# A change to a kernel

A Trainium2 kernel in raw Bass. Each change is traced through the code before it is run; then its result is given, and at the end why.

## The inputs

From the reference program:

~~~python
D_MODEL = 1024
BATCH = 1
SEQ = 256
DEPTH = 2
DEC_BATCH = 8
DEC_SEQ = 1
PAST_LEN = 2048
PAGE_SIZE = 128
MIX_WIDTH = D_MODEL
HG_WIDTH = MIX_WIDTH // 2
HG_HEADS = 4
HG_DK = HG_WIDTH // HG_HEADS
HG_DV = HG_DK
POOL_WIDTH = MIX_WIDTH - HG_WIDTH
POOL_WINDOWS = (2, 4, 8, 16)
POOL_GROUPS = len(POOL_WINDOWS)
POOL_GROUP_W = POOL_WIDTH // POOL_GROUPS
POOL_BUF = max(POOL_WINDOWS) - 1
IN_WIDTH = 4 * HG_WIDTH + POOL_WIDTH
CHUNK = 64
D_FF = 2816
N_EXPERTS = 8
TOP_K = 2
D_FF_E = 1408
N_DENSE = (DEPTH + 1) // 2
N_MOE = DEPTH // 2
EPS = 1e-6
kernel_name = "hgrn2_pool_hybrid_decoder_step"
_drawn_inputs = setup_inputs
def setup_inputs(seed: int = 0) -> dict:
    key = jax.random.key(seed)
    ks = jax.random.split(key, 24)
    f32 = jnp.float32
    def nrm(k, shape, scale):
        return jax.random.normal(k, shape, f32) * scale
    return {
        "x_prompt": nrm(ks[0], (BATCH, SEQ, D_MODEL), 1.0),
        "x_sample": nrm(ks[1], (DEC_BATCH, DEC_SEQ, D_MODEL), 1.0),
        "state_hgrn": nrm(ks[2], (DEPTH, DEC_BATCH, HG_HEADS, HG_DK, HG_DV), 0.5),
        "state_pool": nrm(ks[3], (DEPTH, DEC_BATCH, POOL_BUF, POOL_WIDTH), 1.0),
        "lb_logits": nrm(ks[4], (DEPTH, HG_WIDTH), 0.5),
        "norm_mix": 1.0 + nrm(ks[5], (DEPTH, D_MODEL), 0.02),
        "w_in": nrm(ks[6], (DEPTH, D_MODEL, IN_WIDTH), D_MODEL ** -0.5),
        "w_o": nrm(ks[7], (DEPTH, MIX_WIDTH, D_MODEL), MIX_WIDTH ** -0.5),
        "hg_norm": 1.0 + nrm(ks[8], (DEPTH, HG_WIDTH), 0.02),
        "pool_w": nrm(ks[9], (DEPTH, POOL_GROUPS, POOL_GROUP_W, POOL_GROUP_W), POOL_GROUP_W ** -0.5),
        "pool_scale": 1.0 + nrm(ks[10], (DEPTH, POOL_WIDTH), 0.1),
        "norm_ffn": 1.0 + nrm(ks[11], (DEPTH, D_MODEL), 0.02),
        "ffn_w_gate": nrm(ks[12], (N_DENSE, D_MODEL, D_FF), D_MODEL ** -0.5),
        "ffn_w_up": nrm(ks[13], (N_DENSE, D_MODEL, D_FF), D_MODEL ** -0.5),
        "ffn_w_down": nrm(ks[14], (N_DENSE, D_FF, D_MODEL), D_FF ** -0.5),
        "router": nrm(ks[15], (N_MOE, D_MODEL, N_EXPERTS), D_MODEL ** -0.5),
        "moe_w_gate": nrm(ks[16], (N_MOE, N_EXPERTS, D_MODEL, D_FF_E), D_MODEL ** -0.5),
        "moe_w_up": nrm(ks[17], (N_MOE, N_EXPERTS, D_MODEL, D_FF_E), D_MODEL ** -0.5),
        "moe_w_down": nrm(ks[18], (N_MOE, N_EXPERTS, D_FF_E, D_MODEL), D_FF_E ** -0.5),
        "norm_final": 1.0 + nrm(ks[19], (D_MODEL,), 0.02),
    }
def setup_inputs(seed=0):
    import zlib
    import numpy as np
    out = dict(_drawn_inputs(seed))
    spreads = {}
    factors = {'hg_norm': 4.005, 'norm_final': 8.009, 'norm_ffn': 3.549}
    for name, (base, spread) in spreads.items():
        noise = np.random.default_rng([zlib.crc32(name.encode()), seed]).standard_normal(out[name].shape)
        drawn = base * np.exp(spread * noise) if base else spread * noise
        out[name] = __import__('jax').numpy.asarray(drawn.astype(out[name].dtype))
    for name, factor in factors.items():
        out[name] = (out[name] * factor).astype(out[name].dtype)
    return out
~~~

## The kernel

This version passes the check below. Parts that the changes do not touch are left out, as marked.

~~~python
import concourse.bass as bass
from concourse import mybir
from contextlib import ExitStack
D_MODEL = 1024
SEQ = 256
DEC = 8
DEPTH = 2
T = SEQ + DEC
KT = D_MODEL // 128
HEADS = 4
HG_WIDTH = HEADS * 128
IN_WIDTH = 5 * HG_WIDTH
POOL_BUF = 15
WINDOWS = (2, 4, 8, 16)
D_FF = 2816
FT = D_FF // 128
N_EXPERTS = 8
D_FF_E = 1408
FE = D_FF_E // 128
EPS = 1e-6
CAP = 128
SEG = 128
ROWS = T // 3
TOKEN_TILES = ((0, ROWS), (ROWS, ROWS), (2 * ROWS, ROWS))
LAST_PROMPT = SEQ - 2 * ROWS
LEVELS = (1, 2, 4, 8, 16, 32, 64)
PAD = 16
C_IDENT, C_ONES, C_BEFORE, C_IOTA = 0, 128, 256, 384
# ... lines 29 to 32 left out
C_COLS = C_LOWER + N_EXPERTS * N_EXPERTS
V_MIX, V_FFN, V_FINAL, V_LB, V_HG, V_POOL = 0, 16, 32, 40, 48, 56
V_COLS = 64
RING = 4
PASSES = []
# ... lines 38 to 42 left out
PASS = {p[0]: p for p in PASSES}
GROUPS = (0, 1, 3, 2, 4)
IN0 = [PASS["in0"][1], PASS["in1"][1]]
# ... lines 46 to 54 left out
def build_program(nc, a, o):
# ... lines 56 to 61 left out
    ds = bass.ds
    ctx = ExitStack()
    with ctx:
        def sb(name, shape, dt=f32):
            return ctx.enter_context(nc.sbuf_tensor("sb_" + name, shape, dt))
        def sem(name):
            return ctx.enter_context(nc.semaphore(name))
        consts = sb("consts", [128, C_COLS])
        ident = consts[:, C_IDENT:C_IDENT + 128]
        ones = consts[:, C_ONES:C_ONES + 128]
        before = consts[:, C_BEFORE:C_BEFORE + 128]
        iota = consts[:, C_IOTA:C_IOTA + 128]
        corr = consts[:, C_CORR:C_CORR + 4 * PAD].rearrange("p (g t) -> p g t", g=4)
# ... lines 75 to 81 stand in the diff
        eps = sb("eps", [128, 1])
        root = sb("root", [128, T])
        rstd = sb("rstd", [128, T])
        pool_w = sb("pool_w", [128, 4, 128])
        sample_kq = sb("sample_kq", [128, HEADS, DEC])
        sample_o = sb("sample_o", [128, HEADS, DEC])
        raw = [sb(f"raw{i}", [128, FE, 128]) for i in range(RING)]
        w_hi = [sb(f"w_hi{i}", [128, FE, 128], f32r) for i in range(RING)]
        w_lo = [sb(f"w_lo{i}", [128, FE, 128], f32r) for i in range(RING)]
        router = sb("router", [128, KT, N_EXPERTS])
        logits = sb("logits", [128, 3, N_EXPERTS])
        rank = sb("rank", [128, 3, N_EXPERTS])
        first = sb("first", [128, 3, N_EXPERTS])
# ... lines 95 to 110 left out
        def at(name, shape, offset, dt=f32):
            size = 4
            for n in shape[1:]:
                size *= n
            assert arena_base + offset + size <= arena_end, (name, arena_base + offset + size - arena_end)
            return nc.alloc_sbuf_tensor_at("at_" + name, shape, dt, offset=arena_base + offset)
        act_hi = at("act_hi", [128, KT, T], 0, f32r)
        act_lo = at("act_lo", [128, KT, T], 8448, f32r)
# ... lines 119 to 122 left out
        state = at("state", [128, DEC, HEADS, 128], 16896)
        proj = at("proj", [128, 4, HEADS, T], 33280)
        mix_hi = at("mix_hi", [128, KT, T], 50176, f32r)
        mix_lo = at("mix_lo", [128, KT, T], 58624, f32r)
        up = at("up", [128, 4, PAD + T], 67072)
# ... lines 128 to 139 left out
        pool_past = at("pool_past", [DEC * POOL_BUF, HG_WIDTH], 119680)
        segments = at("segments", [128, HEADS, SEQ], 109440)
        hg_tmp = at("hg_tmp", [128, HEADS, T], 80512)
        new_state = at("new_state", [128, HEADS, 128], 117632)
# ... lines 144 to 150 stand in the diff
        gate_act = [at(f"gate_act{i}", [128, T], 95552 + 1056 * i) for i in range(2)]
        up_in = [at(f"up_in{i}", [128, T], 97664 + 1056 * i) for i in range(2)]
# ... lines 153 to 172 left out
        square_f = at("square_f", [128, KT, T], 90880)
        scaled_f = at("scaled_f", [128, KT, T], 99328)
# ... lines 175 to 187 stand in the diff
        g_gated = sem("g_gated"); logf_done = sem("logf_done"); decay_done = sem("decay_done"); segments_set = sem("segments_set")
        scores_zeroed = sem("scores_zeroed"); diff_done = sem("diff_done"); diff_exp = sem("diff_exp"); sided_done = sem("sided_done")
# ... lines 190 to 192 left out
        state_decayed = sem("state_decayed"); v_spread = sem("v_spread"); state_done = sem("state_done"); state_out = sem("state_out")
# ... lines 194 to 204 left out
        router_in = sem("router_in"); logits_zeroed = sem("logits_zeroed"); routed = sem("routed"); route = sem("route"); route_exp = sem("route_exp")
# ... lines 206 to 214 left out
        y_hi_done = sem("y_hi_done"); y_lo_done = sem("y_lo_done"); scattered = sem("scattered")
        all_in = sem("all_in"); all_w = sem("all_w"); all_spread = sem("all_spread"); all_col = sem("all_col")
# ... lines 217 to 235 stand in the diff
                eng.wait_ge(bank_read, DN0 + 2 * kt + 2)
        TURN = [("gate", 1, k) for k in range(KT)] + [("down", 0, k) for k in range(FE)] + [("up", 1, k) for k in range(KT)]
        SIDE = slice(288, 288 + HEADS * DEC)
# ... lines 239 to 246 stand in the diff
            return j % RING if turn is None else (j + RING) % RAW_RING
        def wait_raw(eng, j, turn):
            if turn is None:
                eng.wait_ge(head_full[j % RING], 16 * (j // RING + 1))
            else:
                eng.wait_ge(moe_full[raw_slot(j, turn)], 16 * (TURN_UNITS // RAW_RING * turn + j // RAW_RING + 1))
# ... lines 253 to 264 stand in the diff
                        sp.wait_ge(lo_done, n0 + 4 * it + s - 3)
# ... lines 266 to 274 stand in the diff
                            load(it, s)
                else:
                    with sp.Fori(first, units // RING) as it:
                        for s in range(RING):
# ... lines 279 to 290 stand in the diff
                slot_n = raw_slot(j, turn)
                if turn is None and j < RING:
                    sp.wait_ge(lo_done, LAST_UNIT - RING + j + 1)
                elif turn is None:
                    sp.wait_ge(moe_lo, u - RING + 1)
                elif turn == 0 and j < RAW_RING - RING:
                    sp.wait_ge(packed_lo, 16)
# ... lines 298 to 302 left out
                src = w[ds(e, 1), 128 * k:128 * (k + 1), :].rearrange("a p n -> p (a n)")
                dst = raw_e[slot_n][:, :, :].rearrange("p a b -> p (a b)")[:, 0:src.shape[1]]
# ... lines 305 to 326 left out
            for i, (t0, rows) in enumerate(TOKEN_TILES):
                sp.wait_ge(y_left, i + 1)
                sp.wait_ge(y_right, i + 1)
                prompt = min(rows, SEQ - t0)
                sp.dma_start(o["y_prompt"][0, t0:t0 + prompt, :], y_rows[0:prompt, i, :]).then_inc(y_out, 16)
            sp.dma_start(o["y_sample"][:, 0, :], y_rows[LAST_PROMPT:ROWS, 2, :]).then_inc(y_out, 16)
# ... lines 333 to 349 stand in the diff
                for kt in range(KT):
# ... lines 351 to 361 stand in the diff
                gp.memset(segments[:, :, :].rearrange("p h (s t) -> p (h s) t", t=SEG)[:, :, 0:1], 0.0).then_inc(segments_set, 1)
                gp.wait_ge(forget_done, 4 * (L + 1))
                gp.tensor_scalar(keys[:, :, :], proj[:, 1, :, :], -1.0, 1.0, ALU.mult, ALU.add).then_inc(keys_done, 1)
                if L:
                    gp.wait_ge(final_out, 16 * L)
# ... lines 367 to 373 left out
                for j, half in enumerate(LEVELS + (SEG,)):
# ... lines 375 to 380 left out
                    width = 2 * half if half < SEG else half
# ... lines 382 to 392 left out
                version, out = ((1, square_w), (3, square_m))[L]
                for b in range(DEC):
                    if b:
                        square_tile(version, out, b - 1)
                    if b == DEC - 1:
                        square_tile(version, out, KT - 1)
                    gp.wait_ge(outer_done, 8 * L + b + 1)
# ... lines 400 to 412 stand in the diff
                            gp.wait_ge(ffn_hi_done, 2 * it + i + 1)
                            at_ft = ds(2 * it + i, 1)
                            gp.tensor_tensor(ffn_lo[:, at_ft, :].rearrange("p a t -> p (a t)"), gate_act[i][:, :],
                                             ffn_hi[:, at_ft, :].rearrange("p a t -> p (a t)").bitcast(f32), ALU.subtract).then_inc(ffn_lo_done, 1)
                    square_x(2, square)
# ... lines 418 to 437 stand in the diff
                    act.wait_ge(unit_used, n - 3)
                act.activation(w_hi[s][:, 0:kts, :], raw[s][:, 0:kts, :], ACT.Copy).then_inc(hi_done, 1)
            def weight_pass(name, body, unroll=False, peel=False):
                i = [p[0] for p in PASSES].index(name)
                _, n0, units, kts = PASSES[i]
                its = units // RING
                def step(it, last):
                    for s in range(RING):
                        n = n0 + 4 * it + s
                        if s == 0 and name[:3] == "out" and it == 0:
                            pass
                        elif s == 0:
                            split(3, n0 // 4 + it, n + 3, kts, guard=not (n0 == 0 and isinstance(it, int) and it == 0))
                        elif not last:
                            split(s - 1, n0 // 4 + it + 1, n + 3, kts)
                        elif i + 1 < len(PASSES):
                            split(s - 1, PASSES[i + 1][1] // 4, PASSES[i + 1][1] + s - 1, PASSES[i + 1][3])
                        if body:
# ... lines 456 to 464 stand in the diff
                if unroll:
                    for it in range(first, its - 1):
                        step(it, False)
                else:
                    with act.Fori(first, its - 1) as it:
                        step(it, False)
                step(its - 1, True)
            def scale_x(version, kt):
                col = (V_MIX, V_FFN, V_MIX + KT)[version]
                wait_x(act, version, kt)
                tile = lambda t: t[:, kt, :] if isinstance(kt, int) else t[:, ds(kt, 1), :].rearrange("p a t -> p (a t)")
                gain = vecs[:, col + kt:col + kt + 1] if isinstance(kt, int) else vecs[:, ds(col + kt, 1)]
                act.activation(tile(act_hi), tile(xT), ACT.Copy, scale=gain).then_inc(norm_hi, 1)
            def inverse_root(nth, b=4):
                act.wait_ge(summed, nth + 1)
# ... lines 480 to 494 stand in the diff
                    if (it, s) == (2, 0):
                        act.wait_ge(bank_read, IN0[L] + 8)
                        act.activation(proj[:, 1, :, :], proj[:, 1, :, :], ACT.Sigmoid).then_inc(sig_done, 1)
                    if (it, s) == (2, 2):
                        act.wait_ge(forget_done, 4 * (L + 1))
                        act.activation(logf[:, :, :], proj[:, 1, :, 0:SEQ], ACT.Ln).then_inc(logf_done, 1)
# ... lines 501 to 506 left out
                def exp_level(j):
                    half = (LEVELS + (SEG,))[j]
# ... lines 509 to 516 left out
                def put(i):
                    act.wait_ge(scored, 17 * L + i + 1)
                    src = bank[4 + i % 4][:, :].rearrange("p (h t) -> p h t", h=HEADS)
# ... lines 520 to 523 left out
                    half = LEVELS[i // 2 - 1]
# ... lines 525 to 706 left out
            for i, (_, rows) in enumerate(TOKEN_TILES):
                b, c = NORM_SUMS[i]
                act.activation(root[0:rows, i:i + 1], bank[b][0:rows, c:c + 1], ACT.Sqrt, scale=1.0 / D_MODEL, bias=eps[0:rows, :]).then_inc(rms_done, 1)
            act.wait_ge(rms_inverted, 3)
            for i, (_, rows) in enumerate(TOKEN_TILES):
                act.wait_ge(turned, i + 1)
# ... lines 713 to 744 stand in the diff
            def weight_pass(name, body, unroll=False):
                i = [p[0] for p in PASSES].index(name)
                _, n0, units, kts = PASSES[i]
                its = units // RING
                def step(it, last):
                    for s in range(RING):
                        n = n0 + 4 * it + s
                        if s == 0 and name[:3] == "out" and it == 0:
                            pass
                        elif s == 0:
                            split(3, n + 3, kts)
                        elif not last:
                            split(s - 1, n + 3, kts)
                        elif i + 1 < len(PASSES):
# ... lines 759 to 765 stand in the diff
                        step(it, False)
                else:
                    with dve.Fori(0, its - 1) as it:
                        step(it, False)
                step(its - 1, True)
            def scale_x(version, kt):
                col = (V_MIX, V_FFN, V_MIX + KT)[version]
                dve.wait_ge(norm_hi, KT * version + kt + 1)
# ... lines 774 to 796 stand in the diff
                        dve.tensor_tensor(proj[:, 0, :, :], proj[:, 0, :, :], sig[:, :, :], ALU.mult).then_inc(q_gated, 1)
                    if (it, s) == (2, 1):
                        dve.wait_ge(lb_step, 11)
# ... lines 800 to 810 left out
                def side(j):
                    half = (LEVELS + (SEG,))[j]
# ... lines 813 to 822 left out
                    dve.tensor_tensor(z[:, :, :, 0:half], e[:, :, :, 0:half], k[:, :, :, 0:half], ALU.mult).then_inc(sided_done, 1)
                    dve.wait_ge(diff_exp, 16 * L + 2 * j + 2)
                    dve.tensor_tensor(z[:, :, :, half:], e[:, :, :, half:], q[:, :, :, half:], ALU.mult).then_inc(sided_done, 1)
                def take(i):
                    dve.wait_ge(scored, 17 * L + i + 1)
                    src = bank[4 + i % 4][:, :].rearrange("p (h t) -> p h t", h=HEADS)
# ... lines 829 to 834 stand in the diff
                def scale_heads(src, tok):
                    for h in range(HEADS):
                        dve.scalar_tensor_tensor(hg_tmp[:, h, tok], src[:, h, :], vecs[:, V_HG + 4 * L + h:V_HG + 4 * L + h + 1],
                                                 proj[:, 3, h, tok], ALU.mult, ALU.mult).then_inc(hgo_scaled, 1)
# ... lines 839 to 843 left out
                src, dst = up, win_a
                for j in range(4):
# ... lines 846 to 853 left out
                    src, dst = dst, (win_b if dst is win_a else win_a)
# ... lines 855 to 1088 left out
            for i, (_, rows) in enumerate(TOKEN_TILES):
                dve.wait_ge(rms_done, i + 2)
                dve.reciprocal(rstd_tok[0:rows, i:i + 1], root[0:rows, i:i + 1]).then_inc(rms_inverted, 1)
            dve.wait_ge(rms_inverted, 3)
            for i, (_, rows) in enumerate(TOKEN_TILES):
                dve.wait_ge(turned, 3 + i + 1)
# ... lines 1095 to 1130 stand in the diff
                            mm = pe.matmul(out[:, 0:T], w_lo[s][:, k, :], hi[:, c, :], start=False,
                                           stop=(c == halves * kts - 1))
                        mm.then_inc(unit_used, 1)
                        if between:
                            between(it, s)
                first = part[0]
# ... lines 1137 to 1150 stand in the diff
                        pe.wait_ge(scores_put, 5 * L + 1)
                    elif i >= 4:
# ... lines 1153 to 1180 left out
                def between(it, s):
                    if (it, s) in PE_LEVELS:
                        score_level(PE_LEVELS[(it, s)])
                def sample_head(h):
                    pe.wait_ge(state_decayed, 4 * L + h + 1)
                    for b in range(DEC):
                        c = SIDE.start + DEC * h + b
# ... lines 1188 to 1198 stand in the diff
                    for h in range(HEADS):
                        mm = pe.transpose(bank[i][:, 128 * h:128 * (h + 1)], v[:, h, SEG * i:SEG * (i + 1)], ident)
                    mm.then_inc(v_turned, 1)
                pe.wait_ge(tables_in, 16)
                pe.wait_ge(past_in, 16 * (L + 1))
                rows = DEC * POOL_BUF
# ... lines 1205 to 1451 left out
            def sum_token_squares(i, kt):
                t0, rows = TOKEN_TILES[i]
# ... lines 1454 to 1470 left out
def constants():
    import numpy as np
    c = np.zeros((128, C_COLS), np.float32)
    i = np.arange(128)
    c[:, C_IDENT:C_IDENT + 128] = np.eye(128)
    c[:, C_ONES:C_ONES + 128] = 1.0
    c[:, C_BEFORE:C_BEFORE + 128] = i[:, None] < i[None, :]
    c[:, C_IOTA:C_IOTA + 128] = i[None, :]
    c[:, C_MASK:C_MASK + 128] = np.eye(128)
    for n, half in enumerate(LEVELS):
        s, t = i[:, None], i[None, :]
        pair = (s // (2 * half) == t // (2 * half)) & (s % (2 * half) < half) & (t % (2 * half) >= half)
        c[:, C_MASK + 128 * (n + 1):C_MASK + 128 * (n + 2)] = pair
    for g, w in enumerate(WINDOWS):
        t = np.arange(PAD)
        c[:, C_CORR + g * PAD:C_CORR + (g + 1) * PAD] = w / np.minimum(t + 1, w).astype(np.float32)
        for b in range(DEC):
            c[POOL_BUF * b + POOL_BUF + 1 - w:POOL_BUF * (b + 1), C_PICK + g * DEC + b] = 1.0
# ... lines 1489 to 1509 stand in the diff
~~~

## The check

Each version is built for the chip and then run in the instruction-level simulator with its race detector on. The run must end, and the outputs must be finite and agree with the reference within bounds. A version can fail by a data race, a semaphore race, a deadlock, NaN or inf, wrong values, a read of memory that it has not written, or a refusal by the build. The simulator fills memory that was never written with NaN and refuses most reads of bytes that still belong to an earlier tile.

## Change 1, to the kernel above

~~~diff
--- before.py
+++ after.py
@@ -75,7 +75,6 @@
         pick = consts[:, C_PICK:C_PICK + 4 * DEC].rearrange("p (g b) -> p g b", g=4)
         xT = sb("xT", [128, KT, T])
         vecs = sb("vecs", [128, V_COLS])
-        vec_rows = sb("vec_rows", [V_COLS, 128])
         lbound = sb("lbound", [128, DEPTH, HEADS])
         lspan = sb("lspan", [128, DEPTH, HEADS])
         lb_tmp = sb("lb_tmp", [128, 4, HEADS])
@@ -144,7 +143,6 @@
         pool_tail = at("pool_tail", [POOL_BUF + DEC, HG_WIDTH], 119680)
         square_w = at("square_w", [128, KT, T], 71552)
         square = at("square", [128, KT, T], 84736)
-        x_rows = at("x_rows", [128, 3, D_MODEL], 97152)
         ffn_hi = at("ffn_hi", [128, FT, T], 33280, f32r)
         ffn_lo = at("ffn_lo", [128, FT, T], 56512, f32r)
         gate_in = [at(f"gate_in{i}", [128, T], 93440 + 1056 * i) for i in range(2)]
@@ -175,13 +173,14 @@
         y_rows = at("y_rows", [128, 3, D_MODEL], 107776)
         h_saved = nc.dram_tensor("h_saved", (128, KT * T), f32).ap()
         bank = [ctx.enter_context(nc.psum_tensor(f"bank{i}", [128, 512], f32)) for i in range(8)]
-        consts_in = sem("consts_in"); tables_in = sem("tables_in"); vecs_in = sem("vecs_in"); x_in = sem("x_in")
+        consts_in = sem("consts_in"); tables_in = sem("tables_in"); vecs_in = sem("vecs_in")
+        x_in = [sem(f"x_in{i}") for i in range(KT // 2)]
         state_in = sem("state_in"); past_in = sem("past_in"); pool_w_in = sem("pool_w_in")
         raw_full = [sem(f"raw_full{i}") for i in range(RING)]
         hi_done = sem("hi_done"); lo_done = sem("lo_done"); unit_used = sem("unit_used"); bank_read = sem("bank_read")
-        vecs_turned = sem("vecs_turned"); vecs_ready = sem("vecs_ready"); lb_step = sem("lb_step"); lb_exp = sem("lb_exp")
+        lb_step = sem("lb_step"); lb_exp = sem("lb_exp")
         eps_set = sem("eps_set")
-        x_turned = sem("x_turned"); x_loaded = sem("x_loaded")
+        x_squared = sem("x_squared")
         squared = sem("squared"); norm_hi = sem("norm_hi"); norm_lo = sem("norm_lo"); summed = sem("summed")
         rooted = sem("rooted"); rstd_done = sem("rstd_done")
         sig_done = sem("sig_done"); q_gated = sem("q_gated"); forget_done = sem("forget_done"); keys_done = sem("keys_done")
@@ -217,19 +216,11 @@
         all_over = sem("all_over"); all_up = sem("all_up"); all_silu = sem("all_silu"); all_act = sem("all_act"); all_down = sem("all_down"); all_added = sem("all_added")
         def unit_source(name, it, s):
             layer = int(name[-1])
-            if name[:2] == "in":
-                w, col = a["w_in"][layer], ds(GROUPS[it] * 512 + s * 128, 128)
-            elif name[:3] == "out":
-                w, col = a["w_o"][layer], ds(it * 512 + s * 128, 128)
-            elif name[:6] == "ffn_up":
-                w, col = (a["ffn_w_gate"], a["ffn_w_up"])[s % 2][0], ds(it * 256 + (s // 2) * 128, 128)
-            else:
-                half = s % 2
-                w, col = a["ffn_w_down"][0, half * D_FF_E:(half + 1) * D_FF_E, :], ds(it * 256 + (s // 2) * 128, 128)
-            return w[:, col].rearrange("(k p) n -> p k n", p=128)
+            units = {"in": a["in_units"], "out": a["out_units"], "ffn_up": a["up_units"], "ffn_down": a["down_units"]}[name[:-1]][layer]
+            return units[ds(RING * it + s, 1)].rearrange("a p k n -> p (a k) n")
         def wait_x(eng, version, kt):
             if version == 0:
-                eng.wait_ge(x_loaded, kt + 1)
+                eng.wait_ge(x_in[kt // 2], 16)
             elif version in (1, 3):
                 eng.wait_ge(bank_read, WO0[(version - 1) // 2] + kt + 1)
             else:
@@ -239,8 +230,10 @@
         HG_SUMS = ((5, slice(0, HEADS * SEG), slice(0, SEG)), (6, slice(0, HEADS * DEC), slice(SEQ, T)), (4, slice(0, HEADS * SEG), slice(SEG, SEQ)))
         PIECES = ((0, 512), (512, 512), (1024, 384))
         CHOSEN, GAP, HALVED, ROUTED = 8, 16, 24, 27
-        SQUARED = [0] + [KT + n * (2 * KT - 1) for n in range(4)]
+        SQUARED = [0] + [4 + n * (2 * KT - 1) for n in range(4)]
         NORM_SUMS = ((3, 0), (4, 0), (4, 1))
+        def in_bank(layer, it, s):
+            return s + RING if layer == 0 and it == 1 else s
         def gather_bank(n):
             return n if n < 4 else 6 + n % 2
         def raw_slot(j, turn):
@@ -253,12 +246,11 @@
         block = ctx.enter_context(nc.Block())
         @block.sync
         def _(sp):
-            sp.dma_start(consts[:, 0:C_BEFORE], a["consts"][:, 0:C_BEFORE]).then_inc(consts_in, 16)
-            for row, name, src in ((V_MIX, "norm_mix", "l (k p) -> (l k) p"), (V_FFN, "norm_ffn", "l (k p) -> (l k) p"),
-                                   (V_FINAL, "norm_final", "(k p) -> k p"), (V_LB, "lb_logits", "l (k p) -> (l k) p"),
-                                   (V_HG, "hg_norm", "l (k p) -> (l k) p"), (V_POOL, "pool_scale", "l (k p) -> (l k) p")):
-                view = a[name].rearrange(src, p=128)
-                sp.dma_start(vec_rows[row:row + view.shape[0], :], view).then_inc(vecs_in, 16)
+            for i in range(KT // 2):
+                sp.dma_start(xT[:, 2 * i:2 * i + 2, :], a["x_cols"][:, 2 * i:2 * i + 2, :]).then_inc(x_in[i], 16)
+            def load_state(layer):
+                for i in range(4):
+                    sp.dma_start(state[:, 2 * i:2 * i + 2, :, :], a["state_cols"][layer, :, 2 * i:2 * i + 2, :, :]).then_inc(state_in, 16)
             for name, n0, units, kts in PASSES:
                 def load(it, s, check=True):
                     if check:
@@ -266,9 +258,18 @@
                     sp.dma_start(raw[s][:, 0:kts, :], unit_source(name, it, s)).then_inc(raw_full[s], 16)
                 first = 0
                 if n0 == 0:
+                    load(0, 1, check=False)
+                    sp.dma_start(consts[:, 0:C_BEFORE], a["consts"][:, 0:C_BEFORE]).then_inc(consts_in, 16)
+                    load(0, 2, check=False)
+                    load(0, 3, check=False)
                     for s in range(RING):
-                        load(0, s, check=False)
-                    first = 1
+                        load(1, s)
+                    load_state(0)
+                    sp.dma_start(consts[:, C_BEFORE:], a["consts"][:, C_BEFORE:]).then_inc(tables_in, 16)
+                    sp.dma_start(pool_past[:, :], a["state_pool"][0].rearrange("b r c -> (b r) c")).then_inc(past_in, 16)
+                    sp.dma_start(pool_w[:, :, :], a["pool_w_cols"][0]).then_inc(pool_w_in, 16)
+                    sp.dma_start(router[:, :, :], a["router_cols"]).then_inc(router_in, 16)
+                    first = 2
                 if name[:2] == "in":
                     for it in range(first, units // RING):
                         for s in range(RING):
@@ -279,12 +280,10 @@
                             load(it, s)
                 if name == "ffn_up0":
                     sp.wait_ge(state_out, 16)
-                    for i in range(4):
-                        sp.dma_start(state[:, 2 * i:2 * i + 2, :, :].rearrange("k b h v -> k (b h) v"),
-                                     a["state_hgrn"][1, 2 * i:2 * i + 2].rearrange("b h k v -> k (b h) v")).then_inc(state_in, 16)
+                    load_state(1)
                     sp.wait_ge(pool_mapped, 4)
                     sp.wait_ge(tail_out, 32)
-                    sp.dma_start(pool_w[:, :, :], a["pool_w"][1].rearrange("g c d -> c g d")).then_inc(pool_w_in, 16)
+                    sp.dma_start(pool_w[:, :, :], a["pool_w_cols"][1]).then_inc(pool_w_in, 16)
                     sp.dma_start(pool_past[:, :], a["state_pool"][1].rearrange("b r c -> (b r) c")).then_inc(past_in, 16)
             def load_e(j, e, kind, k, turn=None):
                 u = j if turn is None else HEAD_UNITS + TURN_UNITS * turn + j
@@ -333,17 +332,22 @@
             sp.wait_ge(y_out, 16 * 4)
         @block.gpsimd
         def _(gp):
-            gp.dma_start(o["new_pool_sample"][:, :, 0:POOL_BUF - 1, :], a["state_pool"][:, :, 1:POOL_BUF, :]).then_inc(shift_out, 16)
             gp.memset(eps[:, :], EPS).then_inc(eps_set, 1)
             gp.memset(logits[:, :, :], 0.0).then_inc(logits_zeroed, 1)
+            for n, (to, of, width, squares, sums) in enumerate(((0, 2, 2, 2, 0), (4, 6, 2, 4, 0), (0, 4, 2, 4, 2), (0, 1, 1, 4, 3))):
+                gp.wait_ge(x_squared, squares)
+                if sums:
+                    gp.wait_ge(squared, sums)
+                gp.tensor_tensor(square[:, to:to + width, :], square[:, to:to + width, :], square[:, of:of + width, :], ALU.add).then_inc(squared, 1)
+            gp.dma_start(o["new_pool_sample"][:, :, 0:POOL_BUF - 1, :], a["state_pool"][:, :, 1:POOL_BUF, :]).then_inc(shift_out, 16)
             def square_tile(version, out, kt):
-                if version and kt == 0:
+                if kt == 0:
                     gp.wait_ge(summed, version)
                 wait_x(gp, version, kt)
                 n = SQUARED[version] + 2 * kt
-                dst = out[:, kt, :] if version == 0 or kt == 0 else out[:, 1 + kt % 2, :]
+                dst = out[:, kt, :] if kt == 0 else out[:, 1 + kt % 2, :]
                 gp.tensor_tensor(dst, xT[:, kt, :], xT[:, kt, :], ALU.mult).then_inc(squared, 1)
-                if version and kt:
+                if kt:
                     gp.wait_ge(squared, n)
                     gp.tensor_tensor(out[:, 0, :], out[:, 0, :], dst, ALU.add).then_inc(squared, 1)
             def square_x(version, out):
@@ -351,11 +355,8 @@
                     square_tile(version, out, kt)
             for layer in range(DEPTH):
                 L = layer
-                if layer == 0:
-                    square_x(0, square)
                 gp.wait_ge(unit_used, IN0[L] + 1)
                 gp.memset(up[:, :, 0:PAD], 0.0).then_inc(pads_zeroed, 1)
-                gp.wait_ge(x_loaded, KT)
                 gp.memset(scores[:, :, :, :], 0.0).then_inc(scores_zeroed, 1)
                 gp.memset(segments[:, :, :], 1.0).then_inc(segments_set, 1)
                 gp.wait_ge(segments_set, 2 * L + 1)
@@ -400,13 +401,12 @@
                     gp.wait_ge(state_decayed, 4 * (L + 1))
                     gp.tensor_tensor(state[:, b, :, :], outer[:, b % 2, :, :], state[:, b, :, :], ALU.add).then_inc(state_done, 1)
                 gp.wait_ge(state_done, 8 * (L + 1))
-                gp.dma_start(o["new_hgrn_sample"][layer].rearrange("b h k v -> k (b h) v"),
-                             state[:, :, :, :].rearrange("k b h v -> k (b h) v")).then_inc(state_out, 16)
+                gp.dma_start(o["new_hgrn_sample"][layer], state[:, :, :, :]).then_inc(state_out, 16)
                 gp.wait_ge(tail_copied, L + 1)
                 gp.dma_start(o["new_pool_prompt"][layer, 0], pool_tail[0:POOL_BUF, :]).then_inc(tail_out, 16)
                 gp.dma_start(o["new_pool_sample"][layer, :, POOL_BUF - 1, :], pool_tail[POOL_BUF:, :]).then_inc(tail_out, 16)
                 gp.wait_ge(final_copied, L + 1)
-                gp.dma_start(o["new_hgrn_prompt"][layer, 0].rearrange("h k v -> k h v"), new_state[:, :, :]).then_inc(final_out, 16)
+                gp.dma_start(o["new_hgrn_prompt"][layer], new_state[:, :, :]).then_inc(final_out, 16)
                 if layer == 0:
                     with gp.Fori(0, FT // 2) as it:
                         for i in range(2):
@@ -418,20 +418,8 @@
             gp.wait_ge(shift_out, 16)
         @block.scalar
         def _(act):
-            for i in range(2):
-                act.dma_start(x_rows[0:ROWS, i, :], a["x_prompt"][0, ROWS * i:ROWS * (i + 1), :]).then_inc(x_in, 16)
-            act.dma_start(x_rows[0:LAST_PROMPT, 2, :], a["x_prompt"][0, 2 * ROWS:SEQ, :]).then_inc(x_in, 16)
-            act.dma_start(x_rows[LAST_PROMPT:ROWS, 2, :], a["x_sample"][:, 0, :]).then_inc(x_in, 16)
-            act.wait_ge(x_in, 64)
-            act.dma_start(consts[:, C_BEFORE:], a["consts"][:, C_BEFORE:]).then_inc(tables_in, 16)
-            act.dma_start(pool_past[:, :], a["state_pool"][0].rearrange("b r c -> (b r) c")).then_inc(past_in, 16)
-            act.dma_start(pool_w[:, :, :], a["pool_w"][0].rearrange("g c d -> c g d")).then_inc(pool_w_in, 16)
-            for i in range(4):
-                act.dma_start(state[:, 2 * i:2 * i + 2, :, :].rearrange("k b h v -> k (b h) v"),
-                              a["state_hgrn"][0, 2 * i:2 * i + 2].rearrange("b h k v -> k (b h) v")).then_inc(state_in, 16)
-            act.dma_start(router[:, :, :], a["router"][0].rearrange("(k p) e -> p k e", p=128)).then_inc(router_in, 16)
-            act.wait_ge(lb_step, 3)
-            act.activation(lb_tmp[:, 1:3, :], lb_tmp[:, 1:3, :], ACT.Exp).then_inc(lb_exp, 1)
+            act.dma_start(vecs[:, :], a["vecs"]).then_inc(vecs_in, 16)
+            act.dma_start(raw[0][:, 0:KT, :], unit_source("in0", 0, 0)).then_inc(raw_full[0], 16)
             def split(s, k, n, kts, guard=True):
                 act.wait_ge(raw_full[s], 16 * (k + 1))
                 if guard:
@@ -456,9 +444,16 @@
                             body(it, s)
                 first = 0
                 if n0 == 0:
-                    for s in range(3):
+                    act.wait_ge(vecs_in, 16)
+                    for kt in range(2):
+                        scale_x(0, kt)
+                    split(0, 0, 0, kts, guard=False)
+                    for kt in range(2, KT):
+                        scale_x(0, kt)
+                    for s in range(1, 3):
                         split(s, 0, s, kts, guard=False)
-                    inverse_root(0)
+                        for i in range(2 * s - 2, 2 * s):
+                            act.activation(square[:, 2 * i:2 * i + 2, :], xT[:, 2 * i:2 * i + 2, :], ACT.Square).then_inc(x_squared, 1)
                 if n0 == 0 or peel:
                     step(0, False)
                     first = 1
@@ -480,15 +475,16 @@
                 act.activation(root[:, :], bank[b][:, 0:T], ACT.Ln, scale=1.0 / D_MODEL, bias=eps[:, :]).then_inc(rooted, 1)
                 act.wait_ge(rooted, nth + 1)
                 act.activation(rstd[:, :], root[:, :], ACT.Exp, scale=-0.5).then_inc(rstd_done, 1)
-            act.wait_ge(vecs_ready, 1)
             act.wait_ge(eps_set, 1)
-            for kt in range(KT):
-                scale_x(0, kt)
             for layer in range(DEPTH):
                 L = layer
                 if layer:
                     inverse_root(2)
                 def mixer_step(it, s):
+                    if (it, s) == (0, 1) and L == 0:
+                        inverse_root(0, 7)
+                        act.wait_ge(lb_step, 3)
+                        act.activation(lb_tmp[:, 1:3, :], lb_tmp[:, 1:3, :], ACT.Exp).then_inc(lb_exp, 1)
                     if (it, s) == (1, 0):
                         act.wait_ge(bank_read, IN0[L] + 4)
                         act.activation(sig[:, :, :], proj[:, 0, :, :], ACT.Sigmoid).then_inc(sig_done, 1)
@@ -713,32 +709,28 @@
                 act.activation(y_rows[0:rows, i, 0:512], bank[i][0:rows, :], ACT.Copy, scale=rstd_tok[0:rows, i:i + 1]).then_inc(y_left, 1)
         @block.vector
         def _(dve):
-            dve.wait_ge(vecs_turned, 1)
-            dve.tensor_copy(vecs[:, :], bank[7][:, 0:V_COLS]).then_inc(vecs_ready, 1)
-            dve.wait_ge(vecs_ready, 1)
+            dve.wait_ge(vecs_in, 16)
             l0, l1 = vecs[:, V_LB:V_LB + HEADS], vecs[:, V_LB + HEADS:V_LB + 2 * HEADS]
             top, e0, e1, inv = (lb_tmp[:, i, :] for i in range(4))
             dve.tensor_tensor(top, l0, l1, ALU.max).then_inc(lb_step, 1)
             dve.wait_ge(lb_step, 1)
             dve.tensor_tensor(e0, l0, top, ALU.subtract).then_inc(lb_step, 1)
             dve.tensor_tensor(e1, l1, top, ALU.subtract).then_inc(lb_step, 1)
-            dve.wait_ge(lb_exp, 1)
-            dve.tensor_tensor(top, e0, e1, ALU.add).then_inc(lb_step, 1)
-            dve.wait_ge(lb_step, 4)
-            dve.reciprocal(inv, top).then_inc(lb_step, 1)
-            dve.wait_ge(lb_step, 5)
-            dve.tensor_tensor(e0, e0, inv, ALU.mult).then_inc(lb_step, 1)
-            dve.tensor_tensor(e1, e1, inv, ALU.mult).then_inc(lb_step, 1)
-            dve.wait_ge(lb_step, 7)
-            dve.tensor_tensor(top, e0, e1, ALU.add).then_inc(lb_step, 1)
-            dve.tensor_tensor(lbound[:, 0, :], e0, e0, ALU.subtract).then_inc(lb_step, 1)
-            dve.wait_ge(lb_step, 8)
-            dve.tensor_tensor(lbound[:, 1, :], top, e0, ALU.subtract).then_inc(lb_step, 1)
-            dve.wait_ge(lb_step, 10)
-            dve.tensor_scalar(lspan[:, :, :], lbound[:, :, :], -1.0, 1.0, ALU.mult, ALU.add).then_inc(lb_step, 1)
-            for kt in range(KT):
-                dve.wait_ge(x_turned, kt + 1)
-                dve.tensor_copy(xT[:, kt, :], bank[kt % 4][:, 0:T]).then_inc(x_loaded, 1)
+            def lower_bounds():
+                dve.wait_ge(lb_exp, 1)
+                dve.tensor_tensor(top, e0, e1, ALU.add).then_inc(lb_step, 1)
+                dve.wait_ge(lb_step, 4)
+                dve.reciprocal(inv, top).then_inc(lb_step, 1)
+                dve.wait_ge(lb_step, 5)
+                dve.tensor_tensor(e0, e0, inv, ALU.mult).then_inc(lb_step, 1)
+                dve.tensor_tensor(e1, e1, inv, ALU.mult).then_inc(lb_step, 1)
+                dve.wait_ge(lb_step, 7)
+                dve.tensor_tensor(top, e0, e1, ALU.add).then_inc(lb_step, 1)
+                dve.tensor_tensor(lbound[:, 0, :], e0, e0, ALU.subtract).then_inc(lb_step, 1)
+                dve.wait_ge(lb_step, 8)
+                dve.tensor_tensor(lbound[:, 1, :], top, e0, ALU.subtract).then_inc(lb_step, 1)
+                dve.wait_ge(lb_step, 10)
+                dve.tensor_scalar(lspan[:, :, :], lbound[:, :, :], -1.0, 1.0, ALU.mult, ALU.add).then_inc(lb_step, 1)
             def split(s, n, kts):
                 dve.wait_ge(hi_done, n + 1)
                 dve.tensor_tensor(w_lo[s][:, 0:kts, :], raw[s][:, 0:kts, :], w_hi[s][:, 0:kts, :].bitcast(f32), ALU.subtract).then_inc(lo_done, 1)
@@ -759,7 +751,12 @@
                             split(s - 1, PASSES[i + 1][1] + s - 1, PASSES[i + 1][3])
                         body(it, s)
                 if n0 == 0:
-                    for s in range(3):
+                    for kt in range(2):
+                        scale_x(0, kt)
+                    split(0, 0, kts)
+                    for kt in range(2, KT):
+                        scale_x(0, kt)
+                    for s in range(1, 3):
                         split(s, s, kts)
                 if unroll:
                     for it in range(its - 1):
@@ -774,23 +771,23 @@
                 tile = lambda t: t[:, kt, :] if isinstance(kt, int) else t[:, ds(kt, 1), :].rearrange("p a t -> p (a t)")
                 gain = vecs[:, col + kt:col + kt + 1] if isinstance(kt, int) else vecs[:, ds(col + kt, 1)]
                 dve.scalar_tensor_tensor(tile(act_lo), tile(xT), gain, tile(act_hi).bitcast(f32), ALU.mult, ALU.subtract).then_inc(norm_lo, 1)
-            dve.wait_ge(x_loaded, KT)
-            for kt in range(KT):
-                scale_x(0, kt)
-            dve.wait_ge(tables_in, 16)
             for layer in range(DEPTH):
                 L = layer
                 def mixer_step(it, s):
-                    n = IN0[L] + 4 * it + s
                     m = 4 * (it - 3) + s - 2
                     if m >= 0:
                         side(m)
                         take(2 * m)
                         take(2 * m + 1)
-                    dve.wait_ge(unit_used, n + 1)
-                    dve.wait_ge(rstd_done, (1, 3)[L])
-                    out = proj[:, GROUPS[it], s, :] if it < 4 else up[:, s, PAD:]
-                    dve.tensor_tensor(out, bank[s][:, 0:T], rstd[:, :], ALU.mult).then_inc(bank_read, 1)
+                    if L == 0 and it == 0 and s < 2:
+                        return
+                    for r in range(3) if L == 0 and (it, s) == (0, 2) else (s,):
+                        dve.wait_ge(unit_used, IN0[L] + 4 * it + r + 1)
+                        dve.wait_ge(rstd_done, (1, 3)[L])
+                        out = proj[:, GROUPS[it], r, :] if it < 4 else up[:, r, PAD:]
+                        dve.tensor_tensor(out, bank[in_bank(L, it, r)][:, 0:T], rstd[:, :], ALU.mult).then_inc(bank_read, 1)
+                    if L == 0 and (it, s) == (0, 3):
+                        lower_bounds()
                     if (it, s) == (1, 3):
                         dve.wait_ge(sig_done, 3 * L + 1)
                         dve.wait_ge(bank_read, IN0[L] + 4)
@@ -829,6 +826,7 @@
                     if i >= 2:
                         dve.wait_ge(scores_taken, 12 * L + i - 1)
                     else:
+                        dve.wait_ge(tables_in, 16)
                         dve.wait_ge(scores_zeroed, L + 1)
                     mask = consts[:, C_MASK + 128 * (i // 2):C_MASK + 128 * (i // 2 + 1)].bitcast(i32)
                     dve.copy_predicated(scores[:, i % 2, :, :], mask.unsqueeze(1).broadcast_to([128, HEADS, SEG]), src).then_inc(scores_taken, 1)
@@ -1095,36 +1093,26 @@
                 dve.tensor_scalar(y_rows[0:rows, i, 512:1024], bank[5 + i][0:rows, :], rstd_tok[0:rows, i:i + 1], None, ALU.mult).then_inc(y_right, 1)
         @block.tensor
         def _(pe):
-            pe.wait_ge(consts_in, 16)
-            pe.wait_ge(vecs_in, 16 * 6)
-            pe.transpose(bank[7][:, 0:V_COLS], vec_rows[:, :], ident[0:V_COLS, 0:V_COLS]).then_inc(vecs_turned, 1)
-            pe.wait_ge(x_in, 64)
-            for kt in range(KT):
-                if kt >= 4:
-                    pe.wait_ge(x_loaded, kt - 3)
-                for i, (t0, rows) in enumerate(TOKEN_TILES):
-                    mm = pe.transpose(bank[kt % 4][:, t0:t0 + rows], x_rows[0:rows, i, 128 * kt:128 * (kt + 1)], ident[0:rows, 0:rows])
-                mm.then_inc(x_turned, 1)
             def sum_squares(nth, square, b):
-                tiles = KT if nth == 0 else 1
-                for kt in range(tiles):
-                    pe.wait_ge(squared, kt + 1 if nth == 0 else SQUARED[nth + 1])
-                    mm = pe.matmul(bank[b][:, 0:T], ones, square[:, kt, :], start=(kt == 0), stop=(kt == tiles - 1))
-                mm.then_inc(summed, 1)
+                pe.wait_ge(squared, SQUARED[nth + 1])
+                pe.matmul(bank[b][:, 0:T], ones, square[:, 0, :], start=True, stop=True).then_inc(summed, 1)
             def weight_pass(name, hi, lo, part=(0, None), between=None, operand=None):
                 _, n0, units, kts = PASS[name]
                 halves = 2 if name[:8] == "ffn_down" else 1
-                def step(it, first=False):
+                def step(it):
                     for s in range(RING):
                         n = n0 + 4 * it + s
                         half = s % halves
-                        out = bank[s - half]
+                        fresh = n0 == 0 and isinstance(it, int) and it < 2
+                        out = bank[in_bank(0, it, s) if fresh else s - half]
                         pe.wait_ge(lo_done, n + 1)
-                        if half == 0 and not first:
+                        if half == 0 and not fresh:
                             pe.wait_ge(bank_read, n - 4 + halves)
+                        if fresh and (it, s) == (1, 3):
+                            pe.wait_ge(rooted, 1)
                         for k in range(kts):
                             c = half * kts + k
-                            if operand:
+                            if operand and (n0 or (it, s) == (0, 0)):
                                 operand(c)
                             pe.matmul(out[:, 0:T], w_hi[s][:, k, :], hi[:, c, :], start=(c == 0), stop=False)
                             pe.matmul(out[:, 0:T], w_hi[s][:, k, :], lo[:, c, :], start=False, stop=False)
@@ -1137,14 +1125,14 @@
                 end = part[1] or units // RING
                 if between or operand:
                     for it in range(first, end):
-                        step(it, first=(n0 + 4 * it == 0))
+                        step(it)
                 else:
                     with pe.Fori(first, end) as it:
                         step(it)
             for layer in range(DEPTH):
                 L = layer
-                nth = 2 * L
-                pe.wait_ge(norm_lo, KT * (nth + 1))
+                if L:
+                    pe.wait_ge(norm_lo, KT * 3)
                 q, k, v = proj[:, 0, :, :], keys[:, :, :], proj[:, 2, :, :]
                 def score(i, left, right):
                     if i == 16:
@@ -1188,11 +1176,18 @@
                         mm = pe.matmul(bank[2][:, c:c + 1], state[:, b, h, :], q[:, h, SEQ + b:SEQ + b + 1], start=True, stop=True)
                     mm.then_inc(sampled, 1)
                 def sums_beside(it, s):
-                    if s == 0:
-                        sum_squares(2 * L, square, 4)
-                pe.wait_ge(x_loaded, KT)
-                weight_pass(f"in{L}", act_hi, act_lo, part=(0, 1), between=sums_beside)
-                weight_pass(f"in{L}", act_hi, act_lo, part=(1, 3))
+                    if (it, s) == (0, (2, 0)[L]):
+                        if L == 0:
+                            pe.wait_ge(consts_in, 16)
+                        sum_squares(2 * L, square, (7, 4)[L])
+                def first_operand(c):
+                    pe.wait_ge(norm_lo, c + 1)
+                if L == 0:
+                    weight_pass("in0", act_hi, act_lo, part=(0, 2), between=sums_beside, operand=first_operand)
+                    weight_pass("in0", act_hi, act_lo, part=(2, 3))
+                else:
+                    weight_pass("in1", act_hi, act_lo, part=(0, 1), between=sums_beside)
+                    weight_pass("in1", act_hi, act_lo, part=(1, 3))
                 weight_pass(f"in{L}", act_hi, act_lo, part=(3, 5), between=between)
                 pe.wait_ge(bank_read, IN0[L] + 20)
                 for i in range(2):
@@ -1489,21 +1484,48 @@
     e = np.arange(N_EXPERTS)
     c[:, C_LOWER:C_LOWER + 64] = (e[None, :] < e[:, None]).reshape(-1)
     return c
-_INS = ["x_prompt", "x_sample", "state_hgrn", "state_pool", "lb_logits", "norm_mix", "w_in", "w_o", "hg_norm", "pool_w", "pool_scale",
-        "norm_ffn", "ffn_w_gate", "ffn_w_up", "ffn_w_down", "router", "moe_w_gate", "moe_w_up", "moe_w_down", "norm_final"]
-_OUTS = [("y_prompt", (1, SEQ, D_MODEL)), ("y_sample", (DEC, 1, D_MODEL)), ("new_hgrn_prompt", (DEPTH, 1, HEADS, 128, 128)),
-         ("new_hgrn_sample", (DEPTH, DEC, HEADS, 128, 128)), ("new_pool_prompt", (DEPTH, 1, POOL_BUF, HG_WIDTH)),
+_OUTS = [("y_prompt", (1, SEQ, D_MODEL)), ("y_sample", (DEC, 1, D_MODEL)), ("new_hgrn_prompt", (DEPTH, 128, HEADS, 128)),
+         ("new_hgrn_sample", (DEPTH, 128, DEC, HEADS, 128)), ("new_pool_prompt", (DEPTH, 1, POOL_BUF, HG_WIDTH)),
          ("new_pool_sample", (DEPTH, DEC, POOL_BUF, HG_WIDTH))]
+def weight_units(w, columns):
+    import numpy as np
+    depth, rows, _ = w.shape
+    blocks = w.reshape(depth, rows // 128, 128, -1, 128)
+    return np.ascontiguousarray(blocks[:, :, :, columns, :].transpose(0, 3, 2, 1, 4))
+def layouts(inputs):
+    import numpy as np
+    v = {n: np.asarray(x) for n, x in inputs.items()}
+    x = np.concatenate([v["x_prompt"][0], v["x_sample"][:, 0]])
+    up = np.stack([weight_units(v["ffn_w_" + n], range(FT)) for n in ("gate", "up")], axis=2)
+    down = np.stack([weight_units(v["ffn_w_down"][:, h * D_FF_E:(h + 1) * D_FF_E], range(KT)) for h in range(2)], axis=2)
+    arrays = {
+        "x_cols": x.T.reshape(KT, 128, T).transpose(1, 0, 2),
+        "vecs": np.concatenate([v[n].reshape(-1, 128) for n in ("norm_mix", "norm_ffn", "norm_final", "lb_logits", "hg_norm", "pool_scale")]).T,
+        "in_units": weight_units(v["w_in"], [4 * g + s for g in GROUPS for s in range(4)]),
+        "out_units": weight_units(v["w_o"], range(KT)),
+        "up_units": up.reshape(1, 2 * FT, 128, KT, 128),
+        "down_units": down.reshape(1, 2 * KT, 128, FT // 2, 128),
+        "state_cols": v["state_hgrn"].transpose(0, 3, 1, 2, 4),
+        "pool_w_cols": v["pool_w"].transpose(0, 2, 1, 3),
+        "router_cols": v["router"][0].reshape(KT, 128, N_EXPERTS).transpose(1, 0, 2),
+        "consts": constants(),
+    }
+    arrays |= {n: v[n] for n in ("state_pool", "moe_w_gate", "moe_w_up", "moe_w_down")}
+    return {n: np.ascontiguousarray(x) for n, x in arrays.items()}
+def arrange(results):
+    import numpy as np
+    prompt = results["new_hgrn_prompt"].transpose(0, 2, 1, 3)[:, None]
+    sample = results["new_hgrn_sample"].transpose(0, 2, 3, 1, 4)
+    return (results["y_prompt"], results["y_sample"], np.ascontiguousarray(prompt), np.ascontiguousarray(sample),
+            results["new_pool_prompt"], results["new_pool_sample"])
 def kernel(**inputs):
-    import numpy as np
     import concourse.bacc as bacc
     from concourse.bass_utils import run_bass_kernel_spmd
     nc = bacc.Bacc("TRN2", target_bir_lowering=False, num_devices=1)
-    arrays = {n: np.ascontiguousarray(inputs[n]) for n in _INS}
-    arrays["consts"] = constants()
+    arrays = layouts(inputs)
     launched = {f"in_{n}_dram": x for n, x in arrays.items()}
     a = {n: nc.dram_tensor(f"in_{n}_dram", x.shape, mybir.dt.float32, kind="ExternalInput").ap() for n, x in arrays.items()}
     o = {n: nc.dram_tensor(f"out_{n}_dram", s, mybir.dt.float32, kind="ExternalOutput").ap() for n, s in _OUTS}
     build_program(nc, a, o)
     r = run_bass_kernel_spmd(nc, [launched], core_ids=[0])
-    return tuple(r.results[0][f"out_{n}_dram"] for n, _ in _OUTS)
+    return arrange({n: r.results[0][f"out_{n}_dram"] for n, _ in _OUTS})
~~~

### Trace

1. Hunks in order.
 - SBUF: `vec_rows` and `x_rows` go.
 - Semaphores: `vecs_turned`, `vecs_ready`, `x_turned`, `x_loaded` go; `x_in` becomes four; `x_squared` is new.
 - `unit_source` reads pre-blocked DRAM units; `wait_x` version 0 waits `x_in[kt // 2]`.
 - `SQUARED` becomes 0, 4, 19, 34, 49; `in_bank` sends layer 0, it 1 to banks 4 to 7.
 - sync: loads xT, the first units, state, tables, pool_past, pool_w and router.
 - gpsimd: four-add tree on `square`; the old version 0 squares and the `x_loaded` wait go; outputs change layout.
 - scalar: loads vecs and unit 0, scales, splits and squares in the head; `inverse_root(0, 7)` moves to (0, 1).
 - vector: `lower_bounds` moves to (0, 3); reads of units 0 to 2 batch at (0, 2); the `tables_in` wait moves into `take`.
 - tensor: input transposes go; the sum goes to bank 7 after unit 2; fresh banks and `first_operand` appear.
 - host: `layouts`, `arrange`, new output shapes.

2. Do the DRAM units match the old slices? `weight_units` gives (depth, column block, p, k, n).
 - In: the columns are `4 * g + s` over `GROUPS`, so entry 4*it+s is column `GROUPS[it]*512 + s*128`, as before. Unit 9 (it 2, s 1) is block 4*3+1 = 13, column 1664, equal to 3*512+128.
 - Up: the stack on axis 2 makes index 2*ft + which; unit 4*it+s gives ft = 2*it + s//2 and which = s%2.
 - Down: index 2*col + half, 16 units of 11 k tiles; the old half and column agree.
 - `rearrange("a p k n -> p (a k) n")` has a = 1 and yields [128, kts, 128], the shape of `raw[s][:, 0:kts, :]`. The names `name[:-1]` are in, out, ffn_up, ffn_down.
 This closes.

3. Other layouts. `vecs` rows are 16+16+8+8+8+8 = 64, at offsets 0, 16, 32, 40, 48, 56, which are the V_ constants. `x_cols` is (p, kt, t). `state_cols` is (L, k, b, h, v), matching `state`. `pool_w_cols` is (L, c, g, d). `router_cols` is (p, k, e). On output, sample (L, k, b, h, v) under (0, 2, 3, 1, 4) gives L, b, h, k, v; prompt (L, k, h, v) under (0, 2, 1, 3) plus `None` gives L, 1, h, k, v. Right.

4. Who writes xT, vecs and raw[0] before the first read? Scalar waits `vecs_in` 16, then `x_in[0]` 16 for kt 0 and 1. Vector waits `vecs_in` itself and `norm_hi` kt+1, which follows scalar's `x_in` wait. The squares cover pairs scaled after `x_in[0..3]`. Each x_in semaphore has one DMA, so 16 means that all of it landed, which the Trainium skill's DMA page asks for. raw[0] comes from scalar's DMA on `raw_full[0]`; `load(1, 0)` waits `lo_done` 1, which follows the split that waited for 16, so the second 16 cannot mix with the first. Closed.

5. Does the square tree count right? Scalar squares pairs 0 and 1 at s = 1, pairs 2 and 3 at s = 2: `x_squared` reaches 4. gpsimd:
 - wait 2, tiles 0:2 += 2:4, `squared` 1;
 - wait 4, tiles 4:6 += 6:8, `squared` 2;
 - wait `squared` 2, tiles 0:2 += 4:6, 3;
 - wait 3, tile 0 += tile 1, 4.
 Each dependent add waits on its producer's completion. The PE waits `SQUARED[1]` = 4. Version 1 then adds 1 + 2*7 = 15, giving 19; at kt 1 the multiply makes 4+1+1 = 6 = n. Version 3 at its end gives 49. The guard `if kt == 0: gp.wait_ge(summed, version)` is only met for versions 1 and up. Counts hold on the printed lines; the final-norm lines are left out.

6. Startup cycle, traced for deadlock.
 - Scalar: scale 0 and 1, split 0, scale 2 to 7, split 1, squares, split 2, squares. Step 0, s 0: split 3 without guard. s 1: split(0, 1, 4) waits `raw_full[0]` 32 and `unit_used` 1; the body then waits `summed` 1.
 - Vector: scale 0 and 1, split 0, scale 2 to 7, splits 1, 2, 3; bodies (0, 0) and (0, 1) return; split for unit 4 needs `hi_done` 5, which scalar issues before its body; the split for unit 5 needs `hi_done` 6, after the root.
 - PE: unit 0 needs `lo_done` 1, and `norm_lo` c+1 for each c up to 8; units 1 and 2 need 2 and 3; the sum waits `consts_in` and `squared` 4. Nothing there needs the root.
 - Sync: `load(1, s)` waits `lo_done` 1 to 4, all reached before the root.
 So `summed` fires, scalar roots, `lb_step` 3 already stands, Exp runs, and split 5 follows. No cycle.

7. Vector body (0, 2): r = 0, 1, 2 wait `unit_used` 1, 2, 3 and `rstd_done` 1, read banks 0, 1, 2, and bring `bank_read` to 3; (0, 3) makes it 4. Then `lower_bounds` waits `lb_exp` 1. Its steps go 4, 5, 6 and 7, 8 and 9, 10, 11. Its first write of `top` is safe: `lb_exp` implies `lb_step` 3, hence the earlier reads are done. The user at (2, 1) waits 11. Closed.

8. PSUM banks. Units 0 to 3 take banks 0 to 3; the sum takes bank 7 with start and stop; units 4 to 7 take 4 to 7. Is unit 7 able to meet scalar's Ln read of bank 7? `if fresh and (it, s) == (1, 3): pe.wait_ge(rooted, 1)`, and `rooted` is raised by that Ln. The bank page of the Trainium skill asks for a semaphore per bank against collision; this supplies it. Unit 8 goes to bank 0 and waits `bank_read` 8-4+1 = 5, more than the 1 needed. Unit 12 waits 9, so unit 8 was read. Vector reads units 4 to 7 through the same `in_bank`.

9. Can scores into banks 4 to 7 overwrite unread units 4 to 7? `between` runs only in part (3, 5), after unit 12 or later, which waited `bank_read` 9; units 4 to 7 are counts 5 to 8. Closed by `pe.wait_ge(bank_read, n - 4 + halves)`. In `part=(2, 3)` `it` is 2, so `it < 2` fails, `fresh` is False and bank s is chosen, as vector reads at it 2.

10. Layer 1: PE waits `norm_lo` 24, as before; the sum is at (0, 0) in bank 4 and `inverse_root(2)` defaults to b 4. `fresh` is False, since n0 is not 0. Matches.

11. gpsimd's removed wait before `memset(scores)`. It named `x_loaded`, which is gone; the address of `scores` is left out. Could it hit `square` (84736 to 93184) before the sum reads it? In the old code the memset followed `unit_used` 1 and the sum also came after that increment, unordered with it; a passing race check therefore excludes such an overlap. `segments` (109440) is clear of `square`. State, pool_past and pool_w loads go to bytes that no earlier instruction shown writes.

12. `tables_in`: vector's first use of the tables on printed lines is the mask in `take(0)` and `take(1)`, each waiting 16; `corr` belongs to the pooling code, whose printed window lines follow the `take` code. The PE keeps its own wait. `ident` and `ones` lie in columns below 256 and follow `consts_in` on the PE. The load sits after `load(1, 3)`, which needs only `lo_done` 4, so it arrives.

13. Weighing. No fault was found. The riskiest new access is bank 7, shared by the squares sum, scalar's Ln and unit 7; `pe.wait_ge(rooted, 1)` orders it. Remaining doubt lies in unseen lines that might still use old counts or removed names. The forecast is that it passes.

Verdict before the run: it passes the check (chance of passing: 87 in 100).

### Result

The version deadlocked.

~~~text
DeadlockException: Deadlock detected!
simulate(): machine quiescent with 10 timeline(s) still parked — deadlock:
  Core 0: ACT waits for SP, SP waits for DVE, DVE waits for ACT.
  The program has branches, so an instruction said to be still to come may never run.
  Core 0: ACT is stuck at I-1307 (EventSemaphore, just before kernel.py:427): raw_full0 (Sem110) is 96 and must be >= 368. SP I-181 (DMACopy, kernel.py:258) adds 16 on each pass of its loop, and SP is stuck in that loop at I-9544; 8 more instructions would add to it.
  Core 0: SP is stuck at I-9544 (FusedRegOps, just before kernel.py:258): lo_done (Sem115) is 20 and must be >= 21. DVE I-2968 (TensorTensor, kernel.py:736) would add 1, but DVE is stuck at it; 51 more instructions would add to it.
  Core 0: DVE is stuck at I-2968 (TensorTensor, kernel.py:736): hi_done (Sem114) is 20 and must be >= 21. ACT I-1308 (Activation, kernel.py:427) would add 1, but comes 1 instruction after I-1307, where ACT is stuck; 55 more instructions would add to it.
  Core 0: PE is stuck at I-4955 (EventSemaphore, just before kernel.py:1143): sided_done (Sem139) is 6 and must be >= 8. DVE I-2971 (TensorTensor, kernel.py:820) would add 1, but 
~~~

## Trying a fix

ACT waits at unit 20 for `raw_full0` 368 = 16 * 23, so k is 22, while 96 = 16 * 6 covers units 0, 4, 8, 12, 16 and 20. In scalar's `weight_pass`, `i` is the pass index that the nested `step` reads. The change's head loop `for i in range(2 * s - 2, 2 * s):` rebinds it and leaves 3. The last step of in0 therefore takes `PASSES[4]`, in1, whose n0 is likely 88, instead of out0 at 20: k is 88 // 4, not 5. SP's `lo_done` 21 is the load of unit 24; DVE's `hi_done` 21 is unit 20; both follow from ACT. The PE part is cut, but its `sided_done` wait hangs on DVE. The repair must leave the pass index intact, so the loop variable is renamed. The vector head loops use only `kt` and `s`.

~~~diff
--- before.py
+++ after.py
@@ -453,6 +453,6 @@
                     for s in range(1, 3):
                         split(s, 0, s, kts, guard=False)
-                        for i in range(2 * s - 2, 2 * s):
-                            act.activation(square[:, 2 * i:2 * i + 2, :], xT[:, 2 * i:2 * i + 2, :], ACT.Square).then_inc(x_squared, 1)
+                        for pair in range(2 * s - 2, 2 * s):
+                            act.activation(square[:, 2 * pair:2 * pair + 2, :], xT[:, 2 * pair:2 * pair + 2, :], ACT.Square).then_inc(x_squared, 1)
                 if n0 == 0 or peel:
                     step(0, False)
~~~

With `i` still 0, the last step of in0 splits unit 20 with k = 5 and waits for 96, which `raw_full0` already has; `hi_done` 21 then frees DVE and SP. The squares and all counts stay the same, and no space is added. The remaining risk is a second fault beyond in0, in left-out lines or in the new layouts, that this deadlock hid. That risk is modest, so a pass is expected. Chance of passing: 88 in 100.

The patched version passed the check.

The pass confirms the rename on the simulator, and no chip ran the patched version. It cures the fault: the pairs squared, their order and every count stay as the change wrote them, and nothing is given up. The first unit 88 of `in1` in the try was a guess at the left-out `PASSES` lines; the wait for 368 agrees with it. The printed lines show no other place to mend.

## Why change 1 failed

The deciding rule is Python's, seen in the code: a nested function reads the enclosing function's variable when it is called, not when it is defined. Before the change no loop in scalar's `weight_pass` rebound `i`; the squares were made on gpsimd. The wrong wait is built into the program, so a chip would hang too (not run); the Trainium skill's page on debugging hangs lists unsatisfiable semaphore waits as a cause.

The trace in hindsight. Step 6 is right about the startup, where its "No cycle" holds, but the search for a deadlock ended there. No step ran the last trip of `in0`, where `elif i + 1 < len(PASSES)` is first taken. Steps 4 and 5 used the new square loop for its tiles and counts but never asked what its variable was already bound to.

The printed function shows `i = [p[0] for p in PASSES].index(name)` above, `PASSES[i + 1]` inside `step`, and the new loop between the definition of `step` and its calls. Carrying the loop's last value into `step(its - 1, True)` would have shown the wrong pass.

Step 13's "No fault was found" and its placing of the remaining doubt in unseen lines were therefore wrong: the fault stood in printed lines. The counts in steps 5, 7 and 8 recount correctly, and neither the message nor the passing run contradicts them.

To carry over. When a change adds a loop to a function that builds instructions, check whether its variable rebinds a name that a nested function reads later, and trace the last trip and the handover to the next pass with the value the loop leaves.
